# A change to a kernel

A Trainium2 kernel in raw Bass. Each change is traced through the code before it is run; then its result is given, and at the end why.

## The inputs

From the reference program:

~~~python
D_MODEL = 1024
BATCH = 1
SEQ = 512
DEPTH = 2
GRID_W = 64
CTX_LEN = 256
N_MIXERS = 2
N_FNET_LAYERS = (DEPTH + 1) // 2
N_RWKV_LAYERS = DEPTH // 2
N_VRES_LAYERS = N_RWKV_LAYERS - 1
FNET_GROUPS = 4
FNET_GROUP_DIM = D_MODEL // FNET_GROUPS
HEAD_SIZE = 64
N_HEADS = D_MODEL // HEAD_SIZE
D_DECAY_LORA = 64
D_AAA_LORA = 64
D_MV_LORA = 32
D_GATE_LORA = 128
N_DIRS = 2
N_EXPERTS = 16
D_EXPERT = 1024
CAPACITY_FACTOR = 2
NORM_EPS = 1e-6
LNX_EPS = 64e-5
HEAD_DIM = 64
N_GROUP_HEADS = 4
GROUP_WIDTH = N_GROUP_HEADS * HEAD_DIM
MIX_WIDTH = 4 * GROUP_WIDTH
MLA_Q_RANK = 256
MLA_KV_RANK = 128
MLA_NOPE = 64
MLA_ROPE = 32
MLA_V = 64
SWA_KV_HEADS = 2
SWA_WINDOW = 128
IDX_HEADS = 8
IDX_DIM = 32
DSA_TOPK = 256
FOX_HEADS = 4
D_FF = 4 * D_MODEL
ROPE_THETA = 10000.0
Q_BLOCK = 128
EPS = 1e-6
IN_WIDTH = sum(IN_SPLITS)
_drawn_inputs = setup_inputs
def setup_inputs(seed=0):
    out = dict(first_inputs(seed))
    for name, value in second_inputs(seed + 1).items():
        if name != "x":
            out[name + "_2"] = value
    return out
def setup_inputs(seed=0):
    import zlib
    import numpy as np
    out = dict(_drawn_inputs(seed))
    spreads = {}
    factors = {'ada_b': 3.033,
     'fnet_bo': 7.535,
     'rw_w1': 3.38,
     'rw_w2': 3.361,
     'rw_lnx_b': 8.0,
     'mla_q_norm_2': 8.0,
     'mla_kv_norm_2': 5.794,
     'swa_sinks_2': 8.0,
     'fox_b_f_2': 3.88}
    for name, (base, spread) in spreads.items():
        noise = np.random.default_rng([zlib.crc32(name.encode()), seed]).standard_normal(out[name].shape)
        drawn = base * np.exp(spread * noise) if base else spread * noise
        out[name] = __import__('jax').numpy.asarray(drawn.astype(out[name].dtype))
    for name, factor in factors.items():
        out[name] = (out[name] * factor).astype(out[name].dtype)
    return out
~~~

## The kernel

This version passes the check below. Parts that the changes do not touch are left out, as marked.

~~~python
import concourse.bass as bass
from concourse import mybir
from contextlib import ExitStack, contextmanager
import math
import numpy as np
D = 1024
KT = D // 128
NX, NC = 512, 256
NE = 16
CAPX, CAPC = 2 * NX // NE, 2 * NC // NE
FILL = CAPX + CAPC
HALF = 512
# ... lines 13 to 16 left out
CH, GC = 64, 4
NCH, NCX = (NX + NC) // CH, NX // CH
# ... lines 19 to 32 left out
for _name, _w in [("ident", 128), ("ones", 128), ("headones", 128), ("iota_row", CAPX + CAPC), ("iota_col", 2),
                  ("chunk", 780), ("level", 12 * CH), ("strict", 2 * CH), ("incl", 2 * CH),
                   ("eye2", CH)]:
# ... lines 36 to 52 left out
for _d in range(2):
    _a = 1 - _d
    _z = [("z", _a, _j) for _j in range(1, 12)]
    RK_PE += [("x0", _d, _b) for _b in range(3)]
# ... lines 57 to 60 left out
    for _l in range(1, 6):
        RK_PE += [("T", _d, _l, _b) for _b in range(3)]
        for _b in range(3):
            RK_PE += [("XX", _d, _l, _b)] + [_z.pop(0) for _ in range(min(1, len(_z)))]
# ... lines 65 to 67 left out
    RK_PE += [("ar", _d, 0), ("bc", _d, 0), ("sb", _a, 2), ("sk", _a, 2), ("ar", _d, 1), ("bc", _d, 1), ("y", _d, 1)]
    RK_PE += [("bk", _a, 2), ("am", _a, 2), ("ar", _d, 2), ("bc", _d, 2), ("y", _d, 2)]
    RK_DVE += [("pp",)] if _d else []
    RK_DVE += [("et", _d)] + [("x0", _d, _b) for _b in range(3)]
    _z = [("z", _a, _j) for _j in range(1, 11)] + [("yf", _a)]
    for _l in range(1, 6):
        for _b in range(3):
            RK_DVE += [("XX", _d, _l, _b)] + [_z.pop(0) for _ in range(min(1, len(_z)))]
# ... lines 76 to 79 left out
    RK_DVE += [("mt", _a, 1)] + ([] if _d else [("cen",)]) + [("ar", _d, 0), ("bc", _d, 0), ("mt", _a, 2)]
    RK_DVE += [("ar", _d, 1), ("bc", _d, 1), ("y", _d, 1), ("ar", _d, 2), ("bc", _d, 2), ("y", _d, 2), ("zi", _d)]
# ... lines 82 to 84 left out
    for _l in range(1, 6):
        RK_ACT += [("T", _d, _l, _b) for _b in range(3)]
# ... lines 87 to 89 left out
    RK_POOL += [("nl", _d, _l, _b) for _l in range(6) for _b in range(3)] + [("qm", _a, 1), ("qm", _a, 2)]
RK_READ = {}
_xx, _t, _a4 = 0, 0, 0
for _name in RK_PE:
# ... lines 94 to 97 left out
    elif _k in ("x0", "XX", "ar", "bc", "y"):
        RK_READ[_name] = {_xx % 2: [("dve", _name)]}
        _xx += 1
    elif _k in ("mv", "T", "wu"):
# ... lines 102 to 119 left out
class Steps:
# ... lines 121 to 123 left out
        at = place_in(self.order, name)
# ... lines 125 to 127 left out
    def one(self, *name):
        n = self.next(*name)
        assert n == 1, name
        return n
# ... lines 132 to 138 left out
    def at(self, more=0):
        v = self.n + more
        for i, per in self.loops:
# ... lines 142 to 180 left out
        self.bank, self.abank, self.width = 0, 0, 8
# ... lines 182 to 188 left out
        self.bank = 0
# ... lines 190 to 198 left out
        self.bank, self.abank, self.width = 0, 0, 4
# ... lines 200 to 211 left out
        for i, per in turn.loops:
# ... lines 213 to 231 left out
def build(nc, slabs_d, vecs_d, tabs1_d, tabs2_d, aux_d, lora_d, x_d, ctx_d, out_d, kv_d):
# ... lines 233 to 235 left out
    AX = mybir.AxisListType.X
    stack = ExitStack()
    with stack:
# ... lines 239 to 252 left out
        rk_pe, rk_dve, rk_act, rk_pool = (sem(n) for n in ("rk_pe", "rk_dve", "rk_act", "rk_pool"))
# ... lines 254 to 329 left out
        vtile, o = cut(work, o, 768), o + 768
# ... lines 331 to 343 left out
        NT, MT = [], []
        for names in (NT, MT, NT, MT):
            names.append(cut(work, o, NCH, CH))
            o += 768
        T = MT
# ... lines 349 to 354 left out
        XX, o = cut(work, o, 2, NCH, CH), o + 2 * 768
        NL, o = cut(work, o, NCH, CH), o + 768
        WU, o = cut(work, o, NCH, 2 * CH), o + 2 * 768
        Vt, o = cut(work, o, NCH, CH), o + 768
# ... lines 359 to 363 left out
        X, XT = XX[:, 0, :, :], XX[:, 1, :, :]
# ... lines 365 to 368 left out
        BK, AM, QB, QK = [], [], [], []
        for z in (hxf, ring_a):
            o = 0
            for names, *shape in ((BK, NCH, 2 * CH), (AM, NCH, 2 * CH), (QB, NCX, CH), (QK, NCX, CH)):
                names.append(cut(z, o, *shape))
                o += math.prod(shape)
        ar = [cut(ring_b, at, NCH, 2 * CH) for at in (0, 1536)]
# ... lines 376 to 383 left out
        eye2 = tab("eye2")
# ... lines 385 to 408 left out
        mx, mxn, sums, esink = ([hcf[:, at + 4 * j:at + 4 * j + 4] for at in (1344, 1920)] for j in range(4))
# ... lines 410 to 439 left out
        BATCHES = [slice(GC * b, GC * b + GC) for b in range(3)]
# ... lines 441 to 454 left out
        CHUNKED = "p (c n) -> p c n"
        def rk_done(engine, p, *name):
            order = {"pe": RK_PE, "dve": RK_DVE, "act": RK_ACT, "pool": RK_POOL}[engine]
            return {"pe": rk_pe, "dve": rk_dve, "act": rk_act, "pool": rk_pool}[engine], rk_count(order, p, name)
        def rk_bank(*name):
            return P[list(RK_READ[name])[0]]
        block = stack.enter_context(nc.Block())
        @block.sync
        def _(sp):
# ... lines 464 to 509 left out
            def load_values(p):
                sp.dma_start(vtile, kv_d[1, p]).then_inc(v_loaded, 16)
# ... lines 512 to 530 left out
        def _(pe):
# ... lines 532 to 552 left out
            def dense(src, segs, then=None):
# ... lines 554 to 594 left out
            for tt in range(6):
                for g in range(4):
# ... lines 597 to 599 left out
                    for k in range(2):
                        src = hx[:, 2 * g + k, tt * 128:(tt + 1) * 128] if tt < 4 else hc[:, 2 * g + k, (tt - 4) * 128:(tt - 3) * 128]
                        m = mm(b[:, :], src, wf[:, 512 * k:512 * k + 512], k, 2)
# ... lines 603 to 629 left out
            def moe(l, ctx):
# ... lines 631 to 663 left out
                with me.loop("expert_ctx" if ctx else "expert", NE // 2) as i:
# ... lines 665 to 697 left out
                    def turned(h):
                        bx = bank(f"T{h}x")
                        for q in range(4):
                            m = pe.transpose(bx[:, q * 128:(q + 1) * 128], hidx[:, q * 128:(q + 1) * 128], ident)
                        if ctx:
                            bcx = bank(f"T{h}c")
# ... lines 704 to 762 left out
                            m.then_inc(ex_filled, 1)
                pe.wait_ge(ex_drained, ex_dve(l, NE // 2 - 1, "sc1" if ctx else "sx7"))
                me.first_bank()
            moe(0, True)
            square_sums([(sqx, KT, NX), (sqc, KT, NC)])
            pe.wait_ge(slab_loaded[me.slot()], me.landed())
            lora = me.next_slab()
            for j, what, mt, ns in W_MIX:
                segs = [(256, NX)] if what in "rg" else [(256, NX), (0, NC)]
                for half in range(ns):
                    if what in "wag":
                        w, first = lora, 128 * "wag".index(what)
                    else:
                        pe.wait_ge(slab_loaded[me.slot()], me.landed())
                        w, first = me.next_slab(), 0
                    pe.wait_ge(drained, me.first_bank())
                    banks = {(m4, at): me.next_bank() for m4 in range(mt) for at, _ in segs}
                    for k in range(KT):
                        pe.wait_ge(fed, me.next("fed"))
                        for m4 in range(mt):
                            for at, n in segs:
                                m = mm(banks[m4, at][:, 0:n], w[:, k, first + m4 * 128:first + (m4 + 1) * 128],
                                       mixed[k % 2][:, at:at + n], k, KT)
                                if k == KT - 1:
                                    m.then_inc(filled, me.add("filled"))
                        if k < KT - 1:
                            m.then_inc(mix_used, 1)
                    if what not in "war":
                        pe.drain().then_inc(slab_used, 1)
            two = (slice(0, 64), slice(64, 128))
            rk = Steps(RK_PE)
            def heads2(out, lhsT, rhs, k=0, n=1):
                for r in two:
                    m = pe.matmul(out[r], lhsT[r], rhs[r], start=(k == 0), stop=(k == n - 1))
                return m
            def turn2(out, in_):
                return heads2(out, in_, eye2)
            def banks(p, *name, after=()):
                front, back = isinstance(p, int) and p < 0, isinstance(p, int) and p == KT
                freed = [(engine, before) + step for steps in RK_FREE[name].values() for engine, step, before in steps
                         if not (front and step[0] in ("bonus", "res")) and not (back and step[0] != "z")]
                for engine in ("dve", "act", "pool"):
                    order = {"dve": RK_DVE, "act": RK_ACT, "pool": RK_POOL}[engine]
                    last = max(((-step[1], place_in(order, step[2:])) for step in list(after) + freed if step[0] == engine), default=None)
                    if last:
                        pe.wait_ge(*rk_done(engine, p + last[0], *order[last[1] - 1]))
                pe.sem_inc(pe_steps)
                return [P[b] for b in RK_READ[name]]
            def chunks(b):
                return range(GC * b, GC * b + GC)
            def first_levels(p, d):
                for b in range(3):
                    out, = banks(p, "x0", d, b, after=[("pool", 0, "nl", d, 0, b)])
                    for q, c in enumerate(chunks(b)):
                        m = turn2(out[:, q * CH:(q + 1) * CH], NL[:, c, :])
                    m.then_inc(rk_pe, rk.one("x0", d, b))
            def turned_values(p):
                pe.wait_ge(v_loaded, p * 16 + 16)
                for h, cc in enumerate((range(0, 8), range(8, NCH))):
                    out, = banks(p, "vt", h)
                    for q, c in enumerate(cc):
                        m = turn2(out[:, q * CH:(q + 1) * CH], vtile[:, c * CH:(c + 1) * CH])
                    m.then_inc(rk_pe, rk.one("vt", h))
            def lora_products(p, d):
                if d == 0:
                    pe.wait_ge(k_loaded, p * 32 + 64)
                for h, (at, n) in enumerate(((NC, NX), (0, NC))):
                    outw, outa = banks(p, "pre", d, h)
                    pe.matmul(outw[:, 0:n], wa2[two[d], 0:128], HW[two[d], at:at + n], start=True, stop=True)
                    pe.matmul(outa[:, 0:n], wa2[two[1 - d], 128:256], HA[two[1 - d], at:at + n], start=True, stop=True).then_inc(rk_pe, rk.next("pre", d, h))
            def key_sums(p):
                for h, (at, n) in enumerate(((0, NC), (NC, NX))):
                    out, = banks(p, "kn", h, after=[("act", 0, "kq")])
                    mm(out[:, 0:n], headones, kn[:, at:at + n], 0, 1).then_inc(rk_pe, rk.one("kn", h))
            def head_sums(p, name, x, engine, step):
                out, = banks(p, name, after=[(engine, 0) + step])
                mm(out[:, :], headones, x, 0, 1).then_inc(rk_pe, rk.next(name))
            def gate_product(p):
                pe.wait_ge(g_loaded, p * 16 + 16)
                out, = banks(p, "gate", after=[("act", 0, "var")])
                mm(out[:, :], g2p, HG, 0, 1).then_inc(rk_pe, rk.next("gate"))
            def values_in(p, d):
                for b in range(3):
                    out, = banks(p, "mv", d, b, after=[("act", 0, "vt", 1), ("dve", 1 - d, "mt", d, b)])
                    for q, c in enumerate(chunks(b)):
                        m = heads2(out[:, q * CH:(q + 1) * CH], MT[d][:, c, :], Vt[:, c, :])
                    m.then_inc(rk_pe, rk.one("mv", d, b))
            def level_t(p, d, l):
                for b in range(3):
                    out, = banks(p, "T", d, l, b, after=[("pool", 0, "nl", d, l, b), ("dve", 0, "XX", d, l - 1, b) if l > 1 else ("dve", 0, "x0", d, b)])
                    for q, c in enumerate(chunks(b)):
                        m = heads2(out[:, q * CH:(q + 1) * CH], NL[:, c, :], X[:, c, :])
                    m.then_inc(rk_pe, rk.one("T", d, l, b))
            def level_x(p, d, l, b):
                out, = banks(p, "XX", d, l, b, after=[("act", 0, "T", d, l, b)])
                for q, c in enumerate(chunks(b)):
                    if l < 5:
                        heads2(out[:, q * CH:(q + 1) * CH], XT[:, c, :], T[d][:, c, :])
                    m = heads2(out[:, 256 + q * CH:256 + (q + 1) * CH], T[d][:, c, :], XT[:, c, :])
                m.then_inc(rk_pe, rk.one("XX", d, l, b))
            def chain(p, d, j):
                c = CHAIN[d][j]
                out, = banks(p, "z", d, j, after=[("dve", d, "zi", d) if j == 1 else ("dve", 0, "z", d, j - 1)]
                             + [("dve", d, "yf", 1 - d)] * (j == GC))
                if c >= GC:
                    m = heads2(P[7][:, CH * (c - GC):CH * (c - GC + 1)], Z[d], Rt[d][:, c - GC, :])
                if j < NCH - 1:
                    m = heads2(out[:, 0:CH], At[d][:, c, :], Z[d])
                m.then_inc(rk_pe, rk.next("z", d, j))
            def scores(p, d, b):
                n = 2 * CH if b else CH
                for name, src in (("sb", bd), ("sk", kd)):
                    out, = banks(p, name, d, b, after=[("dve", 0, "kds", d)])
                    for q, c in enumerate(chunks(b)):
                        m = heads2(out[:, q * 128:q * 128 + n], src[:, c * CH:(c + 1) * CH], ar[d][:, c, 0:n])
                    m.then_inc(rk_pe, rk.next(name, d, b))
            def turned_keys(p, d, b):
                out, = banks(p, "bk", d, b)
                for q, c in enumerate(chunks(b)):
                    for h, src in enumerate((bd, kd)):
                        m = turn2(out[:, q * 128 + h * CH:q * 128 + (h + 1) * CH], src[:, c * CH:(c + 1) * CH])
                m.then_inc(rk_pe, rk.next("bk", d, b))
                out, = banks(p, "am", d, b)
                for q, c in enumerate(chunks(b)):
                    m = turn2(out[:, q * CH:(q + 1) * CH], ar[d][:, c, 0:CH])
                m.then_inc(rk_pe, rk.next("am", d, b))
            def inverse_times(p, d, b):
                out, = banks(p, "wu", d, b, after=[("dve", 0, "XX", d, 5, b), ("act", 0, "mv", d, b)])
                for q, c in enumerate(chunks(b)):
                    m = heads2(out[:, q * 128:(q + 1) * 128], XT[:, c, :], AM[d][:, c, :])
                m.then_inc(rk_pe, rk.one("wu", d, b))
            def chunk_matrices(p, d, b):
                out, = banks(p, "ar", d, b, after=[("act", 0, "wu", d, b)] + [("pool", 1 - d, "qm", d, b)] * (b > 0))
                for q, c in enumerate(chunks(b)):
                    m = heads2(out[:, q * 128:q * 128 + CH], WU[:, c, 0:CH], BK[d][:, c, 0:CH])
                    if b:
                        m = heads2(out[:, q * 128 + CH:(q + 1) * 128], WU[:, c, 0:CH], QB[d][:, c - GC, :])
# ... lines 900 to 915 stand in the diff
            key_sums(-1)
            for b in range(3):
                scores(-1, 0, b)
                turned_keys(-1, 0, b)
            pe.drain().then_inc(rk_pe, rk.rest())
            with me.loop("pair", KT) as p:
                for d in range(2):
                    a = 1 - d
                    first_levels(p, d)
                    if d == 0:
                        turned_values(p)
                    lora_products(p, a)
                    if d == 1:
                        key_sums(p)
                        head_sums(p, "var", sqs, "act", ("sq",))
                        head_sums(p, "bonus", ksr, "dve", ("ksr",))
                    values_in(p, d)
                    for l in range(1, 6):
                        level_t(p, d, l)
                        for b in range(3):
                            level_x(p, d, l, b)
                            if 3 * l + b < NCH + 2:
                                chain(p, a, 3 * l + b - 2)
                        if (d, l) == (1, 2):
                            gate_product(p)
                    scores(p, a, 0)
                    turned_keys(p, a, 0)
                    inverse_times(p, d, 0)
# ... lines 944 to 1102 left out
        def _(act):
# ... lines 1104 to 1114 left out
            def moe(l, ctx):
# ... lines 1116 to 1120 left out
                with me.loop("expert_ctx" if ctx else "expert", NE // 2) as i:
# ... lines 1122 to 1127 left out
                    def turned(h):
                        act.wait_ge(ex_filled, ex_pe(l, i, f"T{h}"))
                        if ctx:
                            act.activation(hidTc[:, 4 * h:4 * h + 4, :].rearrange("p (a c) n -> p c a n", a=2),
                                           ex_bank(l, f"T{h}c")[:, 0:256].rearrange("p (c a n) -> p c a n", c=2, a=2), ACT.Copy)
                        act.activation(hidTx[:, 4 * h:4 * h + 4, :], ex_bank(l, f"T{h}x")[:, :].rearrange("p (q n) -> p q n", q=4),
# ... lines 1134 to 1140 left out
            for what, dst in (("w", HW), ("g", HG)):
# ... lines 1142 to 1149 left out
            ONE = lambda z, n=GC: z.rearrange(CHUNKED, c=n)
            def copied(p, dst, src, *name):
                act.wait_ge(*rk_done("pe", p, *({"nt": "sb"}.get(name[0], name[0]),) + name[1:]))
                act.activation(dst, src, ACT.Copy).then_inc(rk_act, rk.next(*name))
            def turned_values(p):
                copied(p, Vt[:, 0:8, :], ONE(rk_bank("vt", 0)[:, :], 8), "vt", 0)
                copied(p, Vt[:, 8:NCH, :], ONE(rk_bank("vt", 1)[:, 0:256]), "vt", 1)
# ... lines 1157 to 1161 left out
            def sigmoids(p, d):
                act.wait_ge(*rk_done("dve", p if d == 0 else p - 1, "kds", 1 - d))
                for h, (names, lo, hi) in enumerate(((("pw", "pa"), GC, NCH), (("pwc", "pac"), 0, GC))):
# ... lines 1165 to 1167 left out
                    act.activation(lw65[:, lo:hi, 1:65], bw[:, 0:n].rearrange(CHUNKED, c=hi - lo), ACT.Sigmoid, bias=pp[:, d:d + 1]).then_inc(rk_act, rk.next(names[0], d))
# ... lines 1169 to 1171 left out
            def logs(p, dst, bank, bias, scale, *name):
                act.wait_ge(*rk_done("pe", p, *name))
                act.activation(dst, bank, ACT.Ln, bias=bias, scale=scale).then_inc(rk_act, rk.next(*name))
            def key_logs(p):
                logs(p, kn[:, 0:NC], rk_bank("kn", 0)[:, 0:NC], eps[:, 0:1], 1.0, "kn", 0)
                logs(p, kn[:, NC:768], rk_bank("kn", 1)[:, :], eps[:, 0:1], 1.0, "kn", 1)
# ... lines 1178 to 1180 left out
            def variance_logs(p):
                logs(p, sqs, rk_bank("var")[:, :], eps[:, 1:2], 1.0 / CH, "var")
# ... lines 1183 to 1191 left out
            def decays(p, d):
# ... lines 1193 to 1195 left out
                act.activation(Ex.rearrange(CHUNKED, c=NCX), incl[:, GC:NCH, :], ACT.Exp, scale=DECAY)
                act.activation(ETa[d].unsqueeze(2), Lx65[:, :, 64:65], ACT.Exp, scale=DECAY)
                act.activation(E3.rearrange(CHUNKED, c=NCH), incl, ACT.Exp, scale=-DECAY).then_inc(rk_act, rk.next("exps", d))
            def score_copy(p, d, b):
                if b:
                    act.wait_ge(*rk_done("pe", p, "sb", d, b))
                    act.activation(QB[d][:, GC * b - GC:GC * b, :], ONE(rk_bank("sb", d, b)[:, :])[:, :, CH:128], ACT.Copy)
                copied(p, NT[d][:, GC * b:GC * b + GC, :], ONE(rk_bank("sb", d, b)[:, :])[:, :, 0:CH], "nt", d, b)
            def key_copies(p, d, b):
                copied(p, BK[d][:, GC * b:GC * b + GC, :], ONE(rk_bank("bk", d, b)[:, :]), "bk", d, b)
                copied(p, AM[d][:, GC * b:GC * b + GC, 0:CH], ONE(rk_bank("am", d, b)[:, 0:256]), "am", d, b)
            def inverse_copy(p, d, b):
                copied(p, WU[:, GC * b:GC * b + GC, :], ONE(rk_bank("wu", d, b)[:, :]), "wu", d, b)
# ... lines 1209 to 1217 left out
            with me.loop("pair", KT) as p:
                for d in range(2):
# ... lines 1220 to 1227 left out
                    for b in range(3):
                        copied(p, AM[d][:, GC * b:GC * b + GC, CH:128], ONE(rk_bank("mv", d, b)[:, 0:256]), "mv", d, b)
                    for l in range(1, 6):
                        for b in range(3):
                            copied(p, T[d][:, GC * b:GC * b + GC, :], ONE(rk_bank("T", d, l, b)[:, 0:256]), "T", d, l, b)
# ... lines 1233 to 1298 left out
        def _(v):
# ... lines 1300 to 1312 left out
            def bc(x, *shape):
                return x.to_broadcast(list(shape))
# ... lines 1315 to 1326 left out
            def norm(segs, sqs, root, gains):
# ... lines 1328 to 1333 left out
                for res, h, n, j in segs:
# ... lines 1335 to 1337 left out
                    else:
                        tt(h[:, :, :], res[:, :, :], bc(root[:, at:at + n].unsqueeze(1), 128, KT, n), ALU.mult)
# ... lines 1340 to 1363 left out
            for n in range(0, ADA_SLABS, 4):
                v.wait_ge(filled, me.next("filled"))
                b = me.next_bank()
                tt(mods[:, 4 * n:4 * n + 16, :], b[:, :].rearrange("p (q r) -> p q r", r=32)[:, :, 0:2],
                   bc(vec("ada_b")[:, 4 * n:4 * n + 16].unsqueeze(2), 128, 16, 2), ALU.add)
                v.drain().then_inc(drained, 1)
            for l in range(2):
                for j in range(2):
                    m = mod[:, l, 3 * j + 1, :, :]
                    stt(m, m, 1.0, bc(norm_g[:, l, j, :].unsqueeze(2), 128, KT, 2), ALU.add, ALU.mult)
# ... lines 1374 to 1402 left out
            def moe(l, ctx):
# ... lines 1404 to 1415 left out
                tt(af, lg, bc(am.unsqueeze(2), 128, tiles, NE), ALU.subtract)
# ... lines 1417 to 1423 left out
                tt(af, af, bc(am.unsqueeze(2), 128, tiles, NE), ALU.mult)
# ... lines 1425 to 1466 left out
                def picks(first):
                    e2 = bass.ds(first, 2)
                    v.tensor_tensor(pickx.rearrange("p t (j s) -> p t j s", j=2), bc(tab("iota_row")[:, 0:CAPX].unsqueeze(1).unsqueeze(1), 128, 4, 2, CAPX),
                                    bc(stok[:, 0:4, e2].unsqueeze(3), 128, 4, 2, CAPX), ALU.is_equal)
                    if ctx:
                        v.tensor_tensor(pickc.rearrange("p t (j s) -> p t j s", j=2), bc(tab("iota_row")[:, CAPX:CAPX + CAPC].unsqueeze(1).unsqueeze(1), 128, 2, 2, CAPC),
                                        bc(stok[:, 4:6, e2].unsqueeze(3), 128, 2, 2, CAPC), ALU.is_equal)
                    v.drain()
                    if ctx:
                        v.tensor_tensor(wpickc.rearrange("p t (j s) -> p t j s", j=2), pickc.rearrange("p t (j s) -> p t j s", j=2),
                                        bc(aff_wide[:, 4:6, e2].unsqueeze(3), 128, 2, 2, CAPC), ALU.mult)
                    return v.tensor_tensor(wpickx.rearrange("p t (j s) -> p t j s", j=2), pickx.rearrange("p t (j s) -> p t j s", j=2),
                                           bc(aff_wide[:, 0:4, e2].unsqueeze(3), 128, 4, 2, CAPX), ALU.mult)
# ... lines 1480 to 1530 left out
            def shifted(k):
                g = hxg[:, k, :, :]
                src, dst, edge = [
# ... lines 1534 to 1537 left out
                tt(dxg[:, dst[0], dst[1]], g[:, src[0], src[1]], g[:, dst[0], dst[1]], ALU.subtract)
# ... lines 1539 to 1577 left out
                        continue
                    for m4 in range(mt):
                        f = half * 4 + m4
                        v.wait_ge(filled, me.next("filled"))
                        b = me.next_bank()
                        v.tensor_copy({"r": Rx[:, 1:KT + 1, :], "k": Kst[:, :, NC:768], "v": Vst[:, :, NC:768]}[what][:, f, :], b[:, :])
                        v.drain().then_inc(drained, 1)
                        if what != "r":
                            v.wait_ge(filled, me.next("filled"))
                            b = me.next_bank()
                            v.tensor_copy({"k": Kst, "v": Vst}[what][:, f, 0:NC], b[:, 0:NC])
                            v.drain().then_inc(drained, 1)
                    if what != "r" and half:
                        v.drain().then_inc(kv_staged, 1)
            rk = Steps(RK_DVE)
            def column(n):
                return pp[:, n:n + 1]
            def r_of(slot):
                return Rx[:, bass.ds(slot, 1), :].rearrange("p a b -> p (a b)")
            def parameters(p):
                v.tensor_copy(lnxn, pp[:, 7:9])
                v.drain()
                v.tensor_copy(pp[:, 0:9], rwp[:, bass.ds(p + 1, 1), :].rearrange("p a b -> p (a b)"))
                v.drain()
                v.tensor_scalar(column(9), column(5), -1.0, 1.0, ALU.mult, ALU.add).then_inc(rk_dve, rk.next("pp"))
            def totals(p, d):
                v.wait_ge(*rk_done("act", p - 1 if d == 0 else p, "exps", d))
                v.tensor_copy(ETd[d], ETa[d]).then_inc(rk_dve, rk.one("et", d))
            def first_levels(p, d):
                for b in range(3):
                    v.wait_ge(*rk_done("pe", p, "x0", d, b))
                    v.tensor_tensor(X[:, GC * b:GC * b + GC, :], rk_bank("x0", d, b)[:, 0:256].rearrange(CHUNKED, c=GC),
                                    bc(eye2.unsqueeze(1), 128, GC, CH), ALU.add).then_inc(rk_dve, rk.one("x0", d, b))
            def level(p, d, l, b):
                v.wait_ge(*rk_done("pe", p, "XX", d, l, b))
                p4 = rk_bank("XX", d, l, b)[:, :].rearrange("p (x c n) -> p x c n", x=2, c=GC)
                cs_ = slice(GC * b, GC * b + GC)
                if l < 5:
                    v.tensor_tensor(XX[:, :, cs_, :], XX[:, :, cs_, :], p4, ALU.add).then_inc(rk_dve, rk.one("XX", d, l, b))
                else:
                    v.tensor_tensor(XT[:, cs_, :], XT[:, cs_, :], p4[:, 1, :, :], ALU.add).then_inc(rk_dve, rk.one("XX", d, l, b))
            def chain(p, d, j):
                v.wait_ge(*rk_done("pe", p, "z", d, j))
                if j < NCH - 1:
                    c = CHAIN[d][j]
                    v.scalar_tensor_tensor(Z[d], rk_bank("z", d, j)[:, 0:CH], ETd[d][:, c:c + 1], Bc[d][:, c, :], ALU.mult, ALU.add).then_inc(rk_dve, rk.next("z", d, j))
                else:
                    v.tensor_tensor(Y, Y, P[7][:, :], ALU.add).then_inc(rk_dve, rk.next("yf", d))
            def scan(p, d):
                v.wait_ge(*rk_done("act", p, "pac", d))
                m = v.tensor_tensor_scan(Lx, tab("chunk"), lw, 0.0, ALU.mult, ALU.add)
                if d == 1:
                    v.drain()
                    m = v.tensor_tensor(Rev65, bc(Lx65[:, :, 64:65], 128, NCH, 65), Lx65, ALU.subtract)
                m.then_inc(rk_dve, rk.next("scan", d))
            def normed_keys(p):
                v.wait_ge(*rk_done("act", p, "kr"))
                v.scalar_tensor_tensor(kn, ktile, column(4), kn, ALU.mult, ALU.mult).then_inc(rk_dve, rk.next("kkn"))
            def raw_keys(p, d):
                v.wait_ge(*rk_done("act", p, "ka", d))
                v.tensor_tensor(kd, kd, ktile, ALU.mult).then_inc(rk_dve, rk.next("kdk", d))
                v.wait_ge(*rk_done("dve", p if d == 0 else p - 1, "kkn"))
                v.tensor_tensor(bd, bd, kn, ALU.mult).then_inc(rk_dve, rk.one("bdk", d))
                v.wait_ge(*rk_done("dve", p, "kdk", d))
                if d == 0:
                    v.tensor_copy(ksum, kd[:, NC:768]).then_inc(rk_dve, rk.one("ksm", d))
                else:
                    v.tensor_tensor(ksum, ksum, kd[:, NC:768], ALU.add).then_inc(rk_dve, rk.one("ksm", d))
            def decayed_queries(p, d):
                v.wait_ge(*rk_done("act", p, "exps", d))
                v.scalar_tensor_tensor(ar[d][:, :, 0:CH], kn.rearrange(CHUNKED, c=NCH), -1.0, lw65[:, :, 1:65], ALU.mult, ALU.mult).then_inc(rk_dve, rk.next("ara", d))
                v.tensor_tensor(ar[d][:, GC:NCH, CH:128], r_of(p + 2 if d == 0 else p + 1).rearrange(CHUNKED, c=NCX), Ex.rearrange(CHUNKED, c=NCX), ALU.mult).then_inc(rk_dve, rk.one("arr", d))
            def decayed_keys(p, d):
                v.wait_ge(*rk_done("dve", p, "ksm", d))
                v.tensor_tensor(bd, bd, E3, ALU.mult).then_inc(rk_dve, rk.next("bds", d))
                v.tensor_tensor(kd, kd, E3, ALU.mult).then_inc(rk_dve, rk.one("kds", d))
            def weighted_keys(p):
                v.scalar_tensor_tensor(ksr, ksum, column(6), r_of(p + 1), ALU.mult, ALU.mult).then_inc(rk_dve, rk.one("ksr"))
            def masked_scores(p, d, b):
                cs_, xb = slice(GC * b, GC * b + GC), slice(GC * b - GC, GC * b)
                incl_d = bc(tab("incl")[:, d * CH:(d + 1) * CH].unsqueeze(1), 128, GC, CH)
                v.wait_ge(*rk_done("pe", p, "sk", d, b))
                p3 = rk_bank("sk", d, b)[:, :].rearrange(CHUNKED, c=GC)
                if b:
                    v.tensor_tensor(QK[d][:, xb, :], p3[:, :, CH:128], incl_d, ALU.mult)
                v.tensor_tensor(MT[d][:, cs_, :], p3[:, :, 0:CH], bc(tab("strict")[:, d * CH:(d + 1) * CH].unsqueeze(1), 128, GC, CH), ALU.mult).then_inc(rk_dve, rk.next("mt", d, b))
            def centred(p):
                v.wait_ge(*rk_done("pe", p, "mean"))
                v.scalar_tensor_tensor(Yc, rk_bank("mean")[:, :], -1.0 / CH, Y, ALU.mult, ALU.add).then_inc(rk_dve, rk.next("cen"))
            def normed(p):
                v.wait_ge(*rk_done("act", p, "rs"))
                v.tensor_tensor(Yc, Yc, sqs, ALU.mult).then_inc(rk_dve, rk.next("yn"))
            def with_bonus(p):
                v.wait_ge(*rk_done("act", p, "aff"))
                v.tensor_tensor(Yc, Yc, bonus, ALU.add).then_inc(rk_dve, rk.next("res1"))
            def gated(p):
                v.wait_ge(*rk_done("pe", p, "gate"))
                v.wait_ge(*rk_done("dve", p, "res1"))
                v.tensor_tensor(r_of(p), Yc, rk_bank("gate")[:, :], ALU.mult).then_inc(rk_dve, rk.next("res"))
            def bonuses(p):
                v.wait_ge(*rk_done("pe", p, "bonus"))
                v.tensor_tensor(bonus, rk_bank("bonus")[:, :], vtile[:, NC:768], ALU.mult).then_inc(rk_dve, rk.one("bonus"))
            def chunk_matrices(p, d, b):
                cs_, xb = slice(GC * b, GC * b + GC), slice(GC * b - GC, GC * b)
                v.wait_ge(*rk_done("pe", p, "ar", d, b))
                p3 = rk_bank("ar", d, b)[:, :].rearrange(CHUNKED, c=GC)
                if b:
                    v.tensor_tensor(Rt[d][:, xb, :], p3[:, :, CH:128], ar[d][:, cs_, CH:128], ALU.add)
                v.tensor_tensor(At[d][:, cs_, :], p3[:, :, 0:CH], bc(eye2.unsqueeze(1), 128, GC, CH), ALU.add).then_inc(rk_dve, rk.one("ar", d, b))
                v.wait_ge(*rk_done("pe", p, "bc", d, b))
                p3 = rk_bank("bc", d, b)[:, 0:256].rearrange(CHUNKED, c=GC)
                v.tensor_tensor(Bc[d][:, cs_, :], p3, bc(ETd[d][:, cs_].unsqueeze(2), 128, GC, CH), ALU.mult).then_inc(rk_dve, rk.one("bc", d, b))
                if b:
                    v.wait_ge(*rk_done("pe", p, "y", d, b))
                    p2 = rk_bank("y", d, b)[:, 0:256]
                    y = Y[:, 256 * (b - 1):256 * b]
                    if d == 0:
                        v.tensor_copy(y, p2).then_inc(rk_dve, rk.one("y", d, b))
                    else:
                        v.tensor_tensor(y, y, p2, ALU.add).then_inc(rk_dve, rk.one("y", d, b))
            def first_state(p, d):
                v.wait_ge(*rk_done("dve", p, "bc", d, 2))
                v.tensor_copy(Z[d], Bc[d][:, CHAIN[d][0], :]).then_inc(rk_dve, rk.one("zi", d))
# ... lines 1701 to 1714 left out
            v.drain().then_inc(rk_dve, rk.rest())
            with me.loop("pair", KT) as p:
                for d in range(2):
# ... lines 1718 to 1722 left out
                    for l in range(1, 6):
# ... lines 1724 to 1737 left out
                        if l == 4:
                            decayed_keys(p, a)
                            if d == 1:
                                with_bonus(p)
                                v.tensor_copy(lnx, lnxn).then_inc(rk_dve, rk.one("lnx"))
# ... lines 1743 to 1779 left out
            with me.loop("layer", 2) as l:
# ... lines 1781 to 1804 left out
                tt(lf, VT[:, :, TM_W - 4:TM_W], bc(pv[:, 23:27].unsqueeze(1), 128, 4, 4), ALU.add)
# ... lines 1806 to 1814 left out
                for h in range(HEADS):
                    v.tensor_copy(lfb[:, h, :, :], bc(lf[:, :, h:h + 1], 128, 4, 128))
# ... lines 1817 to 1819 left out
                for dst, j in ((QN, 0), (QN, 1), (QR, None), (KN, 0), (KN, 1)):
                    v.wait_ge(filled, me.next("filled"))
                    b = me.next_bank()
                    v.tensor_copy(tile(dst, j), b[:, :])
# ... lines 1824 to 1831 left out
                for r, (dst, j, d) in enumerate(ROPED):
                    x = tile(dst, j)
# ... lines 1834 to 1855 left out
                def logits(u):
                    va, i = ATTENTION[u]
                    S = SS[u % 2]
# ... lines 1859 to 1861 left out
                    mask = causal
                    if va == "swa":
                        mask = tab2("window")[:, 384 - 128 * i + k0:384 - 128 * i + k1]
                    if va == "dsa" and i > 0:
# ... lines 1866 to 1884 left out
                        mask = keep[:, 0:n]
                    for h, (parts, _, _, _) in enumerate(heads(va)):
                        if u >= 2:
                            v.wait_ge(filled_act, me.next("afilled"))
                        if va == "fox":
                            tt(S[:, h, 0:n], causal, cumk[:, h, 0:n], ALU.subtract)
                            v.drain()
                            mask = S[:, h, 0:n]
                        v.wait_ge(filled, me.next("filled"))
                        b = me.next_bank()
                        stt(S[:, h, 0:n], b[:, 0:n], SCALE[va], mask, ALU.mult, ALU.add)
# ... lines 1896 to 1950 left out
            norm([(resx, hx, NX, 0)], [sq2], rstd2, lambda k, j: (vec("final2")[:, k:k + 1], None))
            v.drain().then_inc(asked, me.add("asked"))
        @block.gpsimd
        def _(pool):
            me = Side(pool, K)
            rk = Steps(RK_POOL)
            def masked_scores(p, d, b):
                xb = slice(GC * b - GC, GC * b)
                pool.wait_ge(*rk_done("act", p, "nt", d, b))
                pool.tensor_tensor(QB[d][:, xb, :], QB[d][:, xb, :], tab("incl")[:, d * CH:(d + 1) * CH].unsqueeze(1).to_broadcast([128, GC, CH]),
                                   ALU.mult).then_inc(rk_pool, rk.next("qm", d, b))
            pool.sem_inc(rk_pool, len(RK_POOL) - 2)
            rk.last = len(RK_POOL) - 2
            masked_scores(-1, 0, 1)
            masked_scores(-1, 0, 2)
            assert rk.rest() == 0
            with me.loop("pair", KT) as p:
                for d in range(2):
                    for l in range(6):
                        mask = levels[:, d, l, :].unsqueeze(1).to_broadcast([128, GC, CH])
                        for b in range(3):
                            cs_ = slice(GC * b, GC * b + GC)
                            before = p - 1 if d == 0 else p
                            if l == 0:
                                pool.wait_ge(*rk_done("act", before, "wu", 1 - d, b))
                                pool.wait_ge(*rk_done("act", before, "nt", d, b))
                            elif l == 1:
                                pool.wait_ge(*rk_done("dve", p, "x0", d, b))
                            else:
                                pool.wait_ge(*rk_done("act", p, "T", d, l - 1, b))
                            m = pool.tensor_tensor(NL[:, cs_, :], NT[d][:, cs_, :], mask, ALU.mult)
                            if l == 0:
                                pool.drain()
                                m = pool.tensor_tensor(XT[:, cs_, :], NL[:, cs_, :], eye2.unsqueeze(1).to_broadcast([128, GC, CH]), ALU.add)
                            m.then_inc(rk_pool, rk.one("nl", d, l, b))
                    masked_scores(p, 1 - d, 1)
                    masked_scores(p, 1 - d, 2)
                assert rk.rest() == 0
            with me.loop("layer", 2):
                for u, (va, i) in enumerate(ATTENTION):
                    n = span(va, i)[1] - span(va, i)[0]
                    pool.wait_ge(weighted, me.next("weighted"))
                    pool.tensor_tensor(SS[u % 2][:, :, 0:n], SS[u % 2][:, :, 0:n], sums[u % 2].unsqueeze(2).to_broadcast([128, HEADS, n]), ALU.mult)
                    pool.drain().then_inc(normalised, 1)
        if K.wrong:
            raise ValueError(f"counts of the loops: {sorted(K.wrong)}")
def shape_tables():
    f = np.float32
    p = np.arange(128)
    t1 = {}
    t1["ident"] = np.eye(128)
    t1["ones"] = np.ones((128, 128))
    t1["headones"] = (p[:, None] // 64 == p[None, :] // 64) * 1.0
    t1["iota_row"] = np.broadcast_to(np.arange(96), (128, 96))
    t1["iota_col"] = np.stack([p % CAPX, CAPX + p % CAPC], 1)
    t1["chunk"] = np.broadcast_to((np.arange(780) % 65 != 0) * 1.0, (128, 780))
    s, t = p[:, None] % CH, np.arange(CH)[None, :]
    lev = []
    for d in range(2):
        a, b = (s, t) if d == 0 else (t, s)
        for l in range(6):
            n = 2 ** l
            lev.append((a // (2 * n) == b // (2 * n)) & (a // n % 2 == 0) & (b // n % 2 == 1))
    t1["level"] = np.concatenate(lev, 1)
    t1["strict"] = np.concatenate([s < t, s > t], 1)
    t1["incl"] = np.concatenate([s <= t, s >= t], 1)
    t1["eye2"] = (s == t) * 1.0
# ... lines 2018 to 2041 left out
    def seq(T):
        m = np.arange(T)
        a = 2 * np.pi * (np.outer(m, m) % T) / T
        r = 1.0 / math.sqrt(T * 256)
        both = np.stack([np.cos(a) * r, -np.sin(a) * r])
        return both.reshape(2, T // 128, 128, T).transpose(2, 0, 1, 3).reshape(128, -1)
# ... lines 2048 to 2051 left out
def lay_out(i):
# ... lines 2053 to 2117 left out
    def tiles(v):
        return v.reshape(-1, 128).T
# ... lines 2120 to 2134 left out
    return {"slabs": slabs, "vecs": vecs, "tabs1": tabs1, "tabs2": tabs2, "aux": aux, "lora": lora,
            "xT": np.ascontiguousarray(g["x"][0].T), "ctxT": np.ascontiguousarray(g["ctx"][0].T)}
def kernel(**inputs):
# ... lines 2138 to 2148 left out
    return _np.ascontiguousarray(r.results[0]["outT"].T)[None]
~~~

## The check

Each version is built for the chip and then run in the instruction-level simulator with its race detector on. The run must end, and the outputs must be finite and agree with the reference within bounds. A version can fail by a data race, a semaphore race, a deadlock, NaN or inf, wrong values, a read of memory that it has not written, or a refusal by the build. The simulator fills memory that was never written with NaN and refuses most reads of bytes that still belong to an earlier tile.

## Change 1, to the kernel above

~~~diff
--- before.py
+++ after.py
@@ -900,16 +900,14 @@
                 m.then_inc(rk_pe, rk.one("ar", d, b))
                 out, = banks(p, "bc", d, b)
                 for q, c in enumerate(chunks(b)):
-                    for r in two:
-                        pe.matmul(out[r, q * CH:(q + 1) * CH], BK[d][r, c, 0:CH], WU[r, c, CH:128], start=True, stop=False)
-                        m = pe.matmul(out[r, q * CH:(q + 1) * CH], BK[d][r, c, CH:128], Vt[r, c, :], start=False, stop=True)
+                    heads2(out[:, q * CH:(q + 1) * CH], BK[d][:, c, 0:CH], WU[:, c, CH:128], 0, 2)
+                    m = heads2(out[:, q * CH:(q + 1) * CH], BK[d][:, c, CH:128], Vt[:, c, :], 1, 2)
                 m.then_inc(rk_pe, rk.one("bc", d, b))
                 if b:
                     out, = banks(p, "y", d, b)
                     for q, c in enumerate(chunks(b)):
-                        for r in two:
-                            pe.matmul(out[r, q * CH:(q + 1) * CH], WU[r, c, CH:128], QB[d][r, c - GC, :], start=True, stop=False)
-                            m = pe.matmul(out[r, q * CH:(q + 1) * CH], Vt[r, c, :], QK[d][r, c - GC, :], start=False, stop=True)
+                        heads2(out[:, q * CH:(q + 1) * CH], WU[:, c, CH:128], QB[d][:, c - GC, :], 0, 2)
+                        m = heads2(out[:, q * CH:(q + 1) * CH], Vt[:, c, :], QK[d][:, c - GC, :], 1, 2)
                     m.then_inc(rk_pe, rk.one("y", d, b))
             pe.wait_ge(drained, me.first_bank())
             lora_products(-1, 0)
~~~

### Trace

1. The diff, hunk by hunk, all inside `chunk_matrices` on TensorE.
- "bc": the loop `for r in two` around two matmuls becomes two `heads2` calls with `k, n` = `0, 2` and `1, 2`. It touches the bank of `banks(p, "bc", d, b)`, columns `q * CH:(q + 1) * CH`, and reads `BK[d]`, `WU`, `Vt`.
- "y": the same rewrite on the bank of `banks(p, "y", d, b)`, reading `WU`, `QB[d]`, `Vt`, `QK[d]`.
- The `banks` calls and the `then_inc(rk_pe, ...)` lines are untouched.

2. Operands and flags. `heads2` runs `pe.matmul(out[r], lhsT[r], rhs[r], start=(k == 0), stop=(k == n - 1))` for r = 0:64 and 64:128. With `0, 2`: start True, stop False. With `1, 2`: start False, stop True. These are the old flags. `BK[d][:, c, 0:CH][r]` addresses what `BK[d][r, c, 0:CH]` addressed: 64 partitions by 64 columns. Slicing twice is printed in "ar": `heads2(..., WU[:, c, 0:CH], BK[d][:, c, 0:CH])`. Operands stay in SBUF, the output in PSUM. No new buffer is read, so the writers (`key_copies`, `inverse_copy`, `turned_values`, `score_copy`, `masked_scores`) are the same.

3. Order per chunk. A is the starting matmul, B the accumulating one; 0 is partitions 0:64, 1 is 64:128.
- Old: A0, B0, A1, B1.
- New: A0, A1, B0, B1.
Two accumulation groups are now open at once in one bank.

4. Does A1's start clear the written-bits that B0 needs? The Trainium skill, page "PSUM — Partial Sum Buffer", gives the region a starting matmul clears as the whole 2 KiB bank on the 32-partition quadrants it writes, and calls groups in different quadrants of one bank independent. A0 writes quadrants 0 and 1; A1 writes quadrants 2 and 3. Trace for b = 1, chunks 4 to 7:
- q = 0, c = 4, columns 0:64. A0 clears quadrants 0-1, sets columns 0:64. A1 clears quadrants 2-3 only. B0 finds its bits set and adds. B1 likewise.
- q = 1, columns 64:128. A0 clears quadrants 0-1 again, including the bits of columns 0:64; the data stays and that group is finished.
- q = 3, c = 7, columns 192:256, bytes 768 to 1024 of the bank, inside `[:, 0:256]` that DVE reads.
For b = 0 only "bc" runs, c = 0..3; for b = 2, "y" uses `c - GC` = 4..7 of `NCX` = 8. Each sum is A plus B.

5. Do two row tiles collide in a bank? The same page warns that two TensorE writes from different row tiles of one tiling mode into one bank and quadrant at the same time raise a collision. Row tile 0 (operands on partitions 0:64) writes only quadrants 0-1; row tile 64 writes only quadrants 2-3, because `out[r]`, `lhsT[r]` and `rhs[r]` share r. No quadrant receives both. The old order already had the neighbours B0, A1 and B1, next A0 across tiles in this bank; the new order has more such neighbours of the same kind. A0 and B0 share a row tile and quadrants, with A1 between them, and matmuls start and end in program order (step 6).

6. Does the increment still cover all writes? `m` after the loop is the last matmul `heads2` issued: B1 of q = 3, as before. The Trainium skill, page "TensorE: Matmul & The Clock Gate", states that matmuls are in program order at both start and end, so one increment on the last is sound. DVE waits with `v.wait_ge(*rk_done("pe", p, "bc", d, b))` and `v.wait_ge(*rk_done("pe", p, "y", d, b))` before reading the banks.

7. Counts and waits. Each step still makes one `banks` call (one `pe.sem_inc(pe_steps)`) and one increment of `rk_pe`; four matmuls per chunk, sixteen per step. The removed lines hold no wait. All reordering lies between one `banks` call and its increment, so the waits on freed banks and the later overwrites of `WU`, `Vt`, `BK`, `QB`, `QK` see the same semaphore values at the same last instruction.

8. Does the builder accept a second `start=True` in a bank while the first group lacks its stop? The Trainium skill does not say how a builder tracks open groups. The helper's parameters `k=0, n=1` are shaped for this use, but no printed call passes them before this change. The printed lines show disjoint quadrants.

9. Weighing. No fault is certain. The riskiest new access is A1's start between A0 and B0; `two = (slice(0, 64), slice(64, 128))` closes it by keeping the groups in separate quadrants. The remaining risk is a tool that tracks open groups per whole bank, giving a refusal or wrong values. The forecast is a pass with unchanged results.

Verdict before the run: it passes the check (chance of passing: 88 in 100).

### Result

The version passed the check. It also gave the right result on a Trainium2 chip.

## Why change 1 passed

A near version failed with a data race:

~~~text
PsumBankConflict: PSUM bank conflict (core 0): PE WRITE(bank4) and the earlier PE WRITE(bank4) both use PSUM bank 4, partitions 64-95, and nothing orders them: the earlier instruction is PE instruction #4564 and engine PE is only synchronized with PE instructions through #4562. PSUM collision: two Tensor Engine matmuls from different row tiles (stationary operands at SBUF partitions 64 and 0, tiling mode 64x64) write the same PSUM bank quadrant (partitions 64-127 and 64-127) without ordering. The PE array runs different row tiles of one tiling mode concurrently; on trn2 this is NRT error 1004 (PSUM_COLLISION) at 4 or more fp32 columns per matmul and silently wrong sums at 1-2 columns.
[cut]
~~~

From that version to this one (the hunks that bear on the fault; 8 others are left out):

~~~diff
--- before.py
+++ after.py
@@ -792,10 +792,10 @@
             two = (slice(0, 64), slice(64, 128))
             rk = Steps(RK_PE)
-            def heads2(out, lhsT, rhs, k=0, n=1, src=0, dst=0):
-                for r in range(2):
-                    m = pe.matmul(out[two[r ^ dst]], lhsT[two[r ^ src]], rhs[two[r ^ src]], start=(k == 0), stop=(k == n - 1))
+            def heads2(out, lhsT, rhs, k=0, n=1):
+                for r in two:
+                    m = pe.matmul(out[r], lhsT[r], rhs[r], start=(k == 0), stop=(k == n - 1))
                 return m
-            def turn2(out, in_, src=0, dst=0):
-                return heads2(out, in_, eye2, src=src, dst=dst)
+            def turn2(out, in_):
+                return heads2(out, in_, eye2)
             def banks(p, *name, after=()):
                 front, back = isinstance(p, int) and p < 0, isinstance(p, int) and p == KT
@@ -876,5 +875,5 @@
                     out, = banks(p, name, d, b, after=[("dve", 0, "kds", d)])
                     for q, c in enumerate(chunks(b)):
-                        m = heads2(out[:, q * 128:q * 128 + n], src[:, c * CH:(c + 1) * CH], ar[d][:, c, 0:n], dst=c % 2)
+                        m = heads2(out[:, q * 128:q * 128 + n], src[:, c * CH:(c + 1) * CH], ar[d][:, c, 0:n])
                     m.then_inc(rk_pe, rk.next(name, d, b))
             def turned_keys(p, d, b):
@@ -891,23 +890,23 @@
                 out, = banks(p, "wu", d, b, after=[("dve", 0, "XX", d, 5, b), ("act", 0, "mv", d, b)])
                 for q, c in enumerate(chunks(b)):
-                    m = heads2(out[:, q * 128:(q + 1) * 128], XT[:, c, :], AM[d][:, c, :], dst=c % 2)
+                    m = heads2(out[:, q * 128:(q + 1) * 128], XT[:, c, :], AM[d][:, c, :])
                 m.then_inc(rk_pe, rk.one("wu", d, b))
             def chunk_matrices(p, d, b):
                 out, = banks(p, "ar", d, b, after=[("act", 0, "wu", d, b)] + [("pool", 1 - d, "qm", d, b)] * (b > 0))
                 for q, c in enumerate(chunks(b)):
-                    m = heads2(out[:, q * 128:q * 128 + CH], WU[:, c, 0:CH], BK[d][:, c, 0:CH], src=c % 2)
+                    m = heads2(out[:, q * 128:q * 128 + CH], WU[:, c, 0:CH], BK[d][:, c, 0:CH])
                     if b:
-                        m = heads2(out[:, q * 128 + CH:(q + 1) * 128], WU[:, c, 0:CH], QB[d][:, c - GC, :], src=c % 2)
+                        m = heads2(out[:, q * 128 + CH:(q + 1) * 128], WU[:, c, 0:CH], QB[d][:, c - GC, :])
                 m.then_inc(rk_pe, rk.one("ar", d, b))
                 out, = banks(p, "bc", d, b)
                 for q, c in enumerate(chunks(b)):
-                    heads2(out[:, q * CH:(q + 1) * CH], BK[d][:, c, 0:CH], WU[:, c, CH:128], 0, 2, src=c % 2)
-                    m = heads2(out[:, q * CH:(q + 1) * CH], BK[d][:, c, CH:128], Vt[:, c, :], 1, 2, src=c % 2)
+                    heads2(out[:, q * CH:(q + 1) * CH], BK[d][:, c, 0:CH], WU[:, c, CH:128], 0, 2)
+                    m = heads2(out[:, q * CH:(q + 1) * CH], BK[d][:, c, CH:128], Vt[:, c, :], 1, 2)
                 m.then_inc(rk_pe, rk.one("bc", d, b))
                 if b:
                     out, = banks(p, "y", d, b)
                     for q, c in enumerate(chunks(b)):
-                        heads2(out[:, q * CH:(q + 1) * CH], WU[:, c, CH:128], QB[d][:, c - GC, :], 0, 2, src=c % 2)
-                        m = heads2(out[:, q * CH:(q + 1) * CH], Vt[:, c, :], QK[d][:, c - GC, :], 1, 2, src=c % 2)
+                        heads2(out[:, q * CH:(q + 1) * CH], WU[:, c, CH:128], QB[d][:, c - GC, :], 0, 2)
+                        m = heads2(out[:, q * CH:(q + 1) * CH], Vt[:, c, :], QK[d][:, c - GC, :], 1, 2)
                     m.then_inc(rk_pe, rk.one("y", d, b))
             pe.wait_ge(drained, me.first_bank())
~~~

The rewrite turns the order A0, B0, A1, B1 into A0, A1, B0, B1 (A starts, B accumulates; 0 is partitions 0:64, 1 is 64:128). Two groups from two row tiles are now open in one bank.

The line that keeps this right is `pe.matmul(out[r], lhsT[r], rhs[r], ...)`: one `r` picks operands and output, so each row tile owns two quadrants. By the Trainium skill, "PSUM — Partial Sum Buffer", a starting matmul clears written-bits only on the quadrants it writes, so B0 still adds. The same page measures a collision for different row tiles of one tiling mode on one bank and quadrant, the rule the message applies. The vendor guide it quotes is stricter and names the whole bank; the right result on the chip agrees with the quadrant rule here.

The near version split the index into `out[two[r ^ dst]]` and `lhsT[two[r ^ src]]`. In `scores` with `dst=c % 2`, chunk 0 ends with operands at 64 writing 64:128, and chunk 1 begins with operands at 0 writing 64:128. That fits the message (operands at 64 and 0, both outputs 64-127) and is likely the pair; the lines that give `scores` its bank are left out, so bank 4 cannot be checked here. Its "bc" and "y" calls with `src=c % 2` also send both row tiles into one quadrant; the printed part of the message does not report that conflict.

The trace in hindsight. Steps 4 and 5 decided it: the shared `r` keeps written-bits and row tiles on separate quadrants, and the near version's conflict is the risk step 5 closed. Step 5 gave the measured quadrant rule but left out the vendor's whole-bank wording on the same page. Step 8 rested on unknown behaviour of the builder and left it open. The result settles that doubt and the one in step 9: the build accepted a second `start=True` in a bank with an open group, and both simulator and chip gave right values.

To carry over. When a change interleaves 64-partition matmuls in one PSUM bank, list for each matmul its operand start partition and its output quadrants. Check that no quadrant gets unordered writes from two row tiles, and that no `start=True` lands on the quadrants of a group still open.
